# A change to a kernel

A Trainium2 kernel in raw Bass. Each change is traced through the code before it is run; then its result is given, and at the end why.

## The inputs

From the reference program:

~~~python
D_MODEL = 1024
BATCH = 1
SEQ = 512
DEPTH = 1
CHUNK = 64
N_META = 16
Q_BLOCK = 128
EPS = 1e-6
NEG_INF = -1e30
ROPE_BASE = 10000.0
FOX_HEADS = 8
FOX_HEAD_DIM = D_MODEL // (2 * FOX_HEADS)
FOX_WIDTH = FOX_HEADS * FOX_HEAD_DIM
MLA_HEADS = 8
MLA_NOPE_DIM = 64
MLA_ROPE_DIM = 32
MLA_V_DIM = D_MODEL // (2 * MLA_HEADS)
MLA_Q_RANK = D_MODEL // 4
MLA_KV_RANK = D_MODEL // 8
MLA_QK_DIM = MLA_NOPE_DIM + MLA_ROPE_DIM
MLA_WIDTH = MLA_HEADS * MLA_V_DIM
D_MIX = FOX_WIDTH + MLA_WIDTH
IN_SPLITS = (FOX_WIDTH, FOX_WIDTH, FOX_WIDTH, FOX_HEADS, FOX_WIDTH,
             MLA_Q_RANK, MLA_KV_RANK, MLA_ROPE_DIM, MLA_WIDTH)
D_IN = sum(IN_SPLITS)
CTX_LEN = 256
GRID_W = 64
D_MIX_2 = D_MODEL
HEAD_DIM = 64
ATT_HEADS = 8
ATT_KV_HEADS = 2
GQA_GROUP = ATT_HEADS // ATT_KV_HEADS
D_ATT = ATT_HEADS * HEAD_DIM
D_ATT_KV = ATT_KV_HEADS * HEAD_DIM
ATT_SCALE = HEAD_DIM ** -0.5
ROPE_THETA = 10000.0
ROPE_PAIRS = HEAD_DIM // 4
RWKV_HEADS = 8
RWKV_HEAD = 64
D_DECAY_LORA = 64
def setup_inputs(seed=0):
    out = dict(first_inputs(seed))
    for name, value in second_inputs(seed + 1).items():
        if name != "x":
            out[name + "_2"] = value
    return out
def setup_inputs(seed=0):
    import zlib
    import numpy as np
    out = dict(_drawn_inputs(seed))
    spreads = {}
    factors = {'q_norm': 4.3,
     'kv_norm': 2.828,
     'ctx_2': 4.161,
     'c_ctx_2': 3.316,
     'b_ada_2': 7.604,
     'q_gain_2': 8.0,
     'k_gain_2': 8.0,
     'decay_up_2': 8.0,
     'iclr_a0_2': 5.594,
     'iclr_up_2': 3.306,
     'k_k_2': 3.521,
     'k_a_2': 3.224,
     'lnx_g_2': 8.0,
     'lnx_b_2': 54.134,
     'ln1_b_2': 2.947,
     'ln2_b_2': 2.918}
    for name, (base, spread) in spreads.items():
        noise = np.random.default_rng([zlib.crc32(name.encode()), seed]).standard_normal(out[name].shape)
        drawn = base * np.exp(spread * noise) if base else spread * noise
        out[name] = __import__('jax').numpy.asarray(drawn.astype(out[name].dtype))
    for name, factor in factors.items():
        out[name] = (out[name] * factor).astype(out[name].dtype)
    return out
~~~

## The kernel

This version passes the check below. Parts that the changes do not touch are left out, as marked.

~~~python
from contextlib import ExitStack
import concourse.bass as bass
from concourse import mybir
F32 = mybir.dt.float32
ALU = mybir.AluOpType
ACT = mybir.ActivationFunctionType
AX = mybir.AxisListType.X
P = 128
D = 1024
KT = D // P
SEQ, META, CTX = 512, 16, 256
QT = SEQ // P
TOK2 = CTX + SEQ
# ... lines 14 to 18 left out
RING = 4
SLOT = KT * 512
BANK = 512
EPS1, LN_EPS, GN_EPS, L2_EPS = 1e-6, 1e-5, 64e-5, 1e-12
ALPHA = 2.0 ** 0.25
FOX_SCALE, MLA_SCALE, GQA_SCALE = HD ** -0.5, QK ** -0.5, HD ** -0.5
DECAY = 0.6065306597126334
NEG = -1e30
# ... lines 27 to 38 stand in the diff
                  ("mu", 14), ("w0", 8), ("a0", 8), ("k_k", 4), ("k_a", 4), ("r_k", 4), ("lnx_g", 4), ("lnx_b", 4)):
    VEC[_name] = (_at, _w)
    _at += _w
NVEC = _at
# ... lines 43 to 45 left out
LIVES = [
# ... lines 47 to 57 left out
    ("mqT", 8 * 512, MLAPREP, MLA), ("mkT", 8 * 528, MLAPREP, MLA), ("mv", 5 * 512, MLAPREP, MLA),
    ("xres", 4 * D, MLA, MOD), ("norm_post", D, MLA, MOD),
    ("ytmp", 2 * D, OUT1, MOD),
# ... lines 61 to 74 stand in the diff
    ("grow", D, OUT2, ROUTE), ("ln2", 2 * D, FINAL, FINAL), ("grow2", D, OUT2, EXPERTS),
    ("xn", 4 * D, OUT2, EXPERTS), ("h2T", 2 * D, OUT2, ROUTE), ("router", 128, OUT2, ROUTE),
    ("aff", 64, OUT2, EXPERTS), ("pos", 64, OUT2, EXPERTS),
# ... lines 78 to 82 left out
MAXF = (229344 - 16512) // 4 - RING * SLOT - 64
def place():
# ... lines 85 to 87 left out
    for tries in range(3000):
        placed, at, high = [], {}, None
        for name, size, a, b in sorted(LIVES, key=order):
            off = MAXF - size if name == "xring" else 0
            for o, s in sorted((o, s) for o, s, pa, pb in placed if not (b < pa or pb < a)):
                if off + size <= o:
                    break
                off = max(off, o + s)
# ... lines 96 to 107 left out
for _name, _n, _engines in (("cqkv", 4, "d"), ("cmeta", 1, "d"), ("fv", 4, "da"), ("fmeta", 1, "d"), ("flog", 1, "d"),
                            ("fgate", 4, "a"), ("cq", 2, "d"), ("ckv", 1, "d"), ("kr", 1, "d"), ("fq", 4, "da"), ("fk", 4, "da"), ("mgate", 4, "a")):
# ... lines 110 to 119 left out
for _ph, _name, _i, _ in JOBS:
# ... lines 121 to 144 left out
def unit_list(w):
# ... lines 146 to 150 left out
    part = {"fq": (0, 512), "fk": (512, 512), "fv": (1024, 512), "fgate": (1544, 512), "cqkv": (2056, 416),
            "mgate": (2472, 512)}
    units = []
    for name, i in PROJ1_UNITS:
        src, k, n = cols(w["w_ada_2"][0], i * 512, 512) if name == "ada" else cols(w_in, *part[name])
# ... lines 156 to 184 left out
def program(nc, w, out):
    at, top = place()
    with ExitStack() as ctx:
        arena = ctx.enter_context(nc.sbuf_tensor("arena", [P, top], F32))
        ring = ctx.enter_context(nc.sbuf_tensor("ring", [P, RING, SLOT], F32))
        PS = ctx.enter_context(nc.psum_tensor("PS", [P, 8 * BANK], F32))
        x1_dram = nc.dram_tensor("x1_scratch", (P, 4 * D), F32, kind="Internal").ap()
        sems = {}
        def sem(name):
            if name not in sems:
                sems[name] = ctx.enter_context(nc.semaphore(name))
            return sems[name]
        def stage(name):
            return sem(next(k for k, v in STAGES.items() if name in v))
        def after(name):
            return stage(name), next(v.index(name) + 1 for v in STAGES.values() if name in v)
        def T(name, lo=0, n=None, p=(0, P)):
            off, size = at[name]
# ... lines 203 to 208 stand in the diff
            return T("vec", VEC[name][0] + i, n, p)
        small_at = [0]
# ... lines 211 to 214 left out
        def bank(b, lo=0, n=BANK, p=(0, P)):
            return PS[p[0]:p[1], b * BANK + lo:b * BANK + lo + n]
# ... lines 217 to 220 left out
        def unit(i):
            _, k, n = units[i]
# ... lines 223 to 225 left out
            where = ring[:, slot, :] if slot < RING else T("xring", (slot - RING) * SLOT, SLOT)
# ... lines 227 to 238 left out
        wcs = (small(8), small(8))
# ... lines 240 to 243 left out
        block = ctx.enter_context(nc.Block())
# ... lines 245 to 252 left out
            def link(ins):
                n[0] += 1
                ins.then_inc(sem(name), 1)
                e.wait_ge(sem(name), n[0])
                return ins
# ... lines 258 to 266 left out
        def last_read(i):
            if i < U_UP:
                name, j = PROJ1_UNITS[i]
                last = (name, j) if name == "ada" else ("cmeta", 0) if name == "cqkv" else ("fmeta", 0) if name == "fv" else (name, 3)
                return sem("job_done"), [n for n, a in enumerate(JOBS) if a[1:3] == last][0] + 1
# ... lines 272 to 278 left out
            return sem("job_done"), [n for n, j in enumerate(JOBS) if j[1:3] == LAST_OF_UNIT[i]][0] + 1
        @block.sync
        def _(sp):
            sp.dma_start(C("ident"), w["consts"][:, 0:P]).then_inc(sem("ident_loaded"), 16)
# ... lines 283 to 287 left out
            for i, (src, k, n) in enumerate(units[:U_EXP]):
                if i == RING:
                    sp.dma_start(T("const", P), w["consts"][:, P:NCONST]).then_inc(sem("const_loaded"), 16)
# ... lines 291 to 295 left out
                sp.dma_start(unit(i)[:, :, 0:416] if i == UNIT_OF["cqkv"] else unit(i), src).then_inc(loaded(i)[0], 16)
            for x, (src, _, _) in enumerate(units[U_EXP:]):
# ... lines 298 to 304 left out
                sp.dma_start(unit(U_EXP + x), src).then_inc(loaded(U_EXP + x)[0], 16)
# ... lines 306 to 371 left out
        def att_pe(pe, kind):
            for i in range(PAIRS + 2):
# ... lines 374 to 395 left out
                if 1 <= i < PAIRS + 1:
                    G, qt = BASE[kind] + i - 1, (i - 1) // 4
                    nk = att_chunks(kind, qt)
                    for r in range(2):
# ... lines 400 to 404 left out
                        for c in range(nk):
                            to = bank(4 + r, c * P, P) if c < 4 else bank(6, r * 256 + (c - 4) * P, P)
                            mm = pe.transpose(to, probs[kind][:, G % 2, r, c * P:c * P + P], C("ident"))
                        mm.then_inc(sem("probs_turned"), 1)
                if i >= 2:
# ... lines 410 to 428 left out
                    for r in range(2):
                        m = 2 * p + r
                        lhs = rinv[:, m:m + 1].broadcast_to([P, 64]) if kind == "gqa" else \
# ... lines 432 to 506 left out
        def job_matmuls(pe, name, i, s):
            A, B = 2 * s, 2 * s + 1
# ... lines 509 to 538 left out
            elif name == "flog":
                pe.wait_ge(sem("slot_dve"), emptied([n for n, j in enumerate(JOBS) if j[1] == "fmeta"][0])[1])
# ... lines 541 to 611 left out
        def jobs_pe(pe, phase, before=None):
# ... lines 613 to 626 left out
        gq = T("gq").rearrange("p (t n) -> p t n", n=512)
        raw = T("raw").rearrange("p (b n) -> p b n", b=2)
# ... lines 629 to 635 stand in the diff
            rows = META if i == 4 else P
            def copy(dst, src):
                return e.activation(dst, src, ACT.Copy) if is_act else e.tensor_copy(dst, src)
            if name == "fq":
                for q in range(2):
                    src = bank(A, 0, 512, (q * 64, q * 64 + 64))
                    to = fqT[0:64, 2 * i + q, :]
# ... lines 643 to 645 left out
            if name == "fk":
                for q in range(2):
                    half = (q * 64, q * 64 + 64)
# ... lines 649 to 659 left out
            if name == "ada":
                if i >= 2:
                    e.wait_ge(sem("job_done"), 1 + [n for n, j in enumerate(JOBS) if j[1:3] == ("adac", i - 2)][0])
                return copy(T("adarow", i % 2 * 512, 512), bank(A))
            if name == "adac" and i in PERM:
                half, c = (i % 2 * 64, i % 2 * 64 + 64), i // 2 * 8
# ... lines 666 to 681 left out
            if name in ("cq", "ckv"):
                gain = T("vec", VEC["q_norm"][0] + i, 1) if name == "cq" else T("vec", VEC["kv_norm"][0], 1)
                to = cqT[:, i, :] if name == "cq" else T("ckvT")
# ... lines 685 to 707 left out
            if i >= 2:
                e.wait_ge(sem("shifted"), i - 1)
# ... lines 710 to 713 left out
        def jobs_empty(e, which, phase, after=None):
# ... lines 715 to 727 left out
        ident = C("ident")
# ... lines 729 to 750 left out
        yacc = T("yacc").rearrange("p (j c n) -> p j c n", j=4, n=64)
        lora = T("lora").rearrange("p (d n) -> p d n", d=2)
        SCAN = ("sg", "a", "P", "Ei", "Ev", "Ee", "kd", "alrt0", None, "alrt1", None, "bt", "S", "vN", "R1", "U",
                "AbT", None, "X", "XT", "Z", "AakT", "ArkT", "bkN", None)
        assert len(SCAN) == N_SCAN
        W = {n: T("scan", i * 512, 512) for i, n in enumerate(SCAN) if n}
        alrt = [T("scan", SCAN.index(f"alrt{b}") * 512, 1024).rearrange("p (a s n) -> p a s n", a=2, n=64)
                for b in range(2)]
        bkN = T("scan", SCAN.index("bkN") * 512, 1024).rearrange("p (a d m) -> p d a m", d=2, a=2)
        kkn = T("kkn")
        AbT = T("scan", SCAN.index("AbT") * 512, 1024).rearrange("p (s n) -> p s n", n=128)
        def pcol(b, d, half=0):
            return (2 * b + d) * BANK + half * 256
        def pair(b, half=0):
            return PS[:, 2 * b * BANK:(2 * b + 2) * BANK].rearrange("p (d n) -> p d n", d=2)[:, :, half * 256:
                                                                                            half * 256 + 256]
        def pair4(b, half=0):
            return PS[:, 2 * b * BANK:(2 * b + 2) * BANK].rearrange("p (d s n) -> p d s n", d=2, n=64)[
                :, :, half * 4:half * 4 + 4, :]
        def pair_wide(b, part):
            return PS[:, 2 * b * BANK:(2 * b + 2) * BANK].rearrange("p (d s n) -> p d s n", d=2, n=128)[
                :, :, :, part * 64:part * 64 + 64]
        def both(name):
            return W[name].rearrange("p (d m) -> p d m", d=2)
# ... lines 775 to 781 stand in the diff
            return 64 * (g if d == 0 else (3 - g if g < 4 else 15 - g))
        def kk_sq(j):
            return T("kksq", j * TOK2, TOK2)
        def rep2(ap, n):
            return ap.unsqueeze(1).broadcast_to([ap.shape[0], n, ap.shape[1], ap.shape[2]])
        def affine_norm(dve, link, tag, gb, ready=None):
# ... lines 788 to 798 left out
        def rk_prod(j):
            return T("scan", (4 + j) * 512, 512)
# ... lines 801 to 840 stand in the diff
                    tok = step_tok(g, d)
                    for j in range(4):
                        c = (4 * d + j) * 64
                        pe.matmul(bank(6, c, 64), lora[0:64, d, j * P:j * P + P], wal[0:64, tok:tok + 64],
                                  start=True, stop=True)
                        mm = pe.matmul(bank(7, c, 64), lora[64:128, d, j * P:j * P + P], wal[64:128, tok:tok + 64],
# ... lines 847 to 919 stand in the diff
                    pe.wait_ge(sem("rw_out"), j - 1)
                A = 3 * (j % 2)
                pe.wait_ge(sem("rk_prod"), j + 1)
                pe.matmul(bank(A + 1), C("blockones"), rk_prod(j), start=True, stop=True)
# ... lines 924 to 935 left out
        def experts_pe(pe):
            def gather(p):
                pe.wait_ge(sem("hot_ready"), p + 1)
                for half in range(2):
                    if p >= 1:
                        pe.wait_ge(sem("xin_dve" if half else "xin_act"), p)
# ... lines 942 to 1035 left out
        def rwkv_dve(dve, link):
# ... lines 1037 to 1046 left out
            def running_sums(g):
                dve.wait_ge(sem("sg_tanh"), g + 1)
                dve.tensor_scalar(W["sg"], W["sg"], 0.5, 0.5, ALU.mult, ALU.add).then_inc(sem("sg_ready"), 1)
                dve.wait_ge(sem("sg_ready"), g + 1)
                dve.tensor_tensor_scan(W["P"][:, 0:256], C("seg", 0, 256), W["sg"][:, 0:256], 0.0, ALU.mult, ALU.add)
            def other_sums(g):
                dve.tensor_tensor_scan(W["P"][:, 256:512][:, ::-1], C("seg", 256, 256)[:, ::-1],
                                       W["sg"][:, 256:512][:, ::-1], 0.0, ALU.mult, ALU.add)\
                    .then_inc(sem("p_ready"), 1)
                dve.wait_ge(sem("p_ready"), g + 1)
                dve.tensor_tensor(W["Ee"], W["P"], W["sg"], ALU.subtract).then_inc(sem("ex_ready"), 1)
# ... lines 1058 to 1072 left out
            other_sums(0)
            decayed(0)
            dve.wait_ge(sem("state_clear"), 1)
# ... lines 1076 to 1082 stand in the diff
                dve.wait_ge(sem("ak_done"), g + 1)
                ins = dve.tensor_tensor(both4("AakT"), pair_wide(1, 0), masks("strict"), ALU.mult)
                if lat:
                    ins = dve.tensor_tensor(both4("ArkT"), pair_wide(1, 1), masks("incl"), ALU.mult)
# ... lines 1087 to 1093 stand in the diff
                        if lv == 2:
                            running_sums(g + 1)
                        if lv == 3:
# ... lines 1097 to 1099 left out
                dve.wait_ge(sem("ds_done"), g + 1)
                dve.tensor_tensor(both("S"), both("S"), pair(1, 1), ALU.add).then_inc(sem("s_summed"), 1)
                dve.wait_ge(sem("s_summed"), g + 1)
                dve.wait_ge(sem("wc_ready"), g + 1)
                st = W["S"].rearrange("p (s n) -> p s n", n=64)
                dve.tensor_tensor(st, st, bc(wcs[g % 2], 64), ALU.mult).then_inc(sem("s_ready"), 1)
                if lat:
                    dve.wait_ge(sem("y_done_scan"), g - 3)
# ... lines 1108 to 1116 stand in the diff
                dve.scalar_tensor_tensor(out=rk_prod(j), in0=rT[:, j, :], scalar=T("vec", VEC["r_k"][0] + j, 1),
                                         in1=kT[:, j, CTX:TOK2], op0=ALU.mult, op1=ALU.mult)\
                    .then_inc(sem("rk_prod"), 1)
            y3 = T("yacc").rearrange("p (s n) -> p s n", n=64)
# ... lines 1121 to 1124 left out
            link(dve.tensor_tensor(sq, T("yacc"), T("yacc"), ALU.mult))
# ... lines 1126 to 1128 left out
            link(dve.reciprocal(yst, ystd))
            dve.tensor_tensor(y3, y3, bc(yst, 64), ALU.mult).then_inc(stage("yn_ready"), 1)
# ... lines 1131 to 1137 stand in the diff
        @block.tensor
        def _(pe):
# ... lines 1140 to 1209 left out
                mm.then_inc(sem("qk_turned"), 1)
# ... lines 1211 to 1231 left out
            def mixed(t):
                if t == 3:
                    pe.wait_ge(*after("gt1_ready"))
                for n in range(2):
                    if t == 0:
                        unit_wait(pe, U_OUT2 + n)
                    for k in range(KT):
                        lhs = mixT2[:, k, t * P:t * P + P] if k < 4 else rwT[:, k - 4, t * P:t * P + P]
# ... lines 1240 to 1285 left out
        def _(act):
# ... lines 1287 to 1307 left out
            def log_of_forget(name, i):
                if (name, i) == ("fv", 1):
                    act.wait_ge(sem("slot_dve"), emptied([n for n, j in enumerate(JOBS) if j[1] == "cmeta"][0])[1])
# ... lines 1311 to 1373 left out
            for t in range(6):
                act.wait_ge(sem("qk_turned"), t + 1)
                b = t % 2
                half = t // 3 * 64
# ... lines 1378 to 1386 left out
            act.wait_ge(sem("shifted"), 14)
            act.activation(gl[:, 0:512], gl[:, 0:512], ACT.Sigmoid).then_inc(sem("wal_ready"), 1)
            act.activation(wal[0:64, :], wal[0:64, :], ACT.Tanh).then_inc(sem("wal_ready"), 1)
# ... lines 1390 to 1392 left out
            def rates(g):
# ... lines 1394 to 1396 left out
                act.activation(W["sg"], W["sg"], ACT.Tanh, scale=0.5).then_inc(sem("sg_tanh"), 1)
                act.activation(W["a"], W["a"], ACT.Tanh, scale=0.5).then_inc(sem("a_tanh"), 1)
# ... lines 1399 to 1404 left out
            def decays(g):
                act.wait_ge(sem("p_ready"), g + 1)
                act.activation(W["Ev"], W["P"], ACT.Exp, scale=DECAY).then_inc(sem("ev_ready"), 1)
                act.activation(W["Ei"], W["P"], ACT.Exp, scale=-DECAY).then_inc(sem("ei_ready"), 1)
            def decays_before(g):
                act.wait_ge(sem("ex_ready"), g + 1)
                act.activation(W["Ee"], W["Ee"], ACT.Exp, scale=-DECAY).then_inc(sem("e_ready"), 1)
# ... lines 1412 to 1416 left out
            for g in range(12):
# ... lines 1418 to 1421 left out
                act.wait_ge(sem("x0_masked"), g + 1)
                act.activation(both("vN"), pair(2, 1), ACT.Copy).then_inc(sem("vn_ready"), 1)
                act.wait_ge(sem("rows_done"), g + 1)
                for d in range(2):
                    act.activation(bkN[:, d], bank(6 + d).rearrange("p (a m) -> p a m", a=2), ACT.Copy)\
                        .then_inc(sem("rows_ready"), 1)
                    if d == 0:
                        act.wait_ge(sem("xt_done"), 6 * g + 1)
                        act.activation(both("XT"), pair(2, 0), ACT.Copy).then_inc(sem("xt_ready"), 1)
                for lv in range(1, 6):
                    if lv < 5:
                        act.wait_ge(sem("x_done"), 4 * g + lv)
                        act.activation(both("X"), pair(1, 0), ACT.Copy).then_inc(sem("x_ready"), 1)
                    act.wait_ge(sem("xt_done"), 6 * g + lv + 1)
                    act.activation(both("XT"), pair(2, 0), ACT.Copy).then_inc(sem("xt_ready"), 1)
# ... lines 1437 to 1440 left out
                    if lv == 3:
                        act.wait_ge(sem("r1_done"), g + 1)
                        act.activation(both("R1"), pair(3, 0), ACT.Copy).then_inc(sem("r1_ready"), 1)
# ... lines 1444 to 1447 left out
                act.wait_ge(sem("u_done"), g + 1)
                act.activation(both("U"), pair(0, 1), ACT.Copy).then_inc(sem("u_ready"), 1)
# ... lines 1450 to 1457 left out
            act.dma_start(T("ln1"), w["ln1"].broadcast_to([P, 2 * D])).then_inc(sem("ln1_loaded"), 16)
# ... lines 1459 to 1461 left out
            act.activation(T("grow"), PS[:, 6 * BANK:8 * BANK], ACT.Copy).then_inc(stage("gt1_ready"), 1)
# ... lines 1463 to 1479 left out
            act.activation(T("grow2"), PS[:, 2 * BANK:4 * BANK], ACT.Copy).then_inc(stage("gt2_ready"), 1)
# ... lines 1481 to 1512 left out
            act.dma_start(T("ln2"), w["ln2"].broadcast_to([P, 2 * D])).then_inc(sem("ln2_loaded"), 16)
# ... lines 1514 to 1519 left out
        def _(dve):
# ... lines 1521 to 1539 left out
            qcos = C("qcos").rearrange("p (t n) -> p t n", n=16)
            qsin = C("qsin").rearrange("p (t n) -> p t n", n=16)
# ... lines 1542 to 1561 left out
            def forget_sums(name, i):
# ... lines 1563 to 1573 left out
                if name == "flog":
                    dve.wait_ge(sem("slot_dve"), emptied([n for n, j in enumerate(JOBS) if j[1] == "flog"][0])[1])
# ... lines 1576 to 1607 left out
            def rope_q(name, i):
                dve.wait_ge(sem("slot_dve"), emptied([n for n, j in enumerate(JOBS) if j[1:3] == (name, i)][0])[1])
# ... lines 1610 to 1654 left out
            dve.wait_ge(sem("slot_act"), emptied([n for n, j in enumerate(JOBS) if j[1:3] == ("gq", 3)][0])[1])
# ... lines 1656 to 1665 left out
            acos = C("acos").rearrange("p (t a n) -> p t a n", t=4, a=2)
            asin = C("asin").rearrange("p (t a n) -> p t a n", t=4, a=2)
# ... lines 1668 to 1671 left out
                ins = dve.tensor_tensor(k, k, rep(T("gains", 64, 64), 2), ALU.mult)
# ... lines 1673 to 1682 left out
                link(dve.tensor_tensor(q, q, rep(T("gains", 0, 64), 8), ALU.mult))
# ... lines 1684 to 1694 left out
            for i in range(14):
# ... lines 1696 to 1698 left out
                dve.wait_ge(sem("nbr_ready"), i + 1)
                r, nb = raw[:, i % 2, :], nbr[:, i % 2, :]
                link(dve.scalar_tensor_tensor(out=nb[:, lo:770], in0=nb[:, lo:770], scalar=0.5,
                                              in1=r[:, lo + 1:771], op0=ALU.mult, op1=ALU.subtract))
                mu = T("vec", VEC["mu"][0] + i, 1)
                if i < 4:
                    dl, dc = rT[:, i, :], None
# ... lines 1706 to 1718 stand in the diff
                    dve.wait_ge(sem("gains_loaded"), 16)
                if 2 <= i < 8:
                    head_tile(i - 2)
                if 4 <= i < 8:
                    j = i - 4
                    dve.wait_ge(sem("shifted"), i + 1)
                    link(dve.tensor_scalar(kkT[:, j, :], kT[:, j, :], T("vec", VEC["k_k"][0] + j, 1), None, ALU.mult))
                    dve.tensor_tensor(kk_sq(j), kkT[:, j, :], kkT[:, j, :], ALU.mult).then_inc(sem("kksq_ready"), 1)
                if i == 12:
                    dve.wait_ge(sem("slot_act"), emptied([n for n, j in enumerate(JOBS) if j[1] == "kksum"][0])[1])
                    link(dve.tensor_scalar(kkn[0:8, :], kkn[0:8, :], L2_EPS, None, ALU.max))
                    dve.reciprocal(kkn[0:8, :], kkn[0:8, :]).then_inc(stage("kkn_ready"), 1)
            def normed_keys(j):
                dve.wait_ge(sem("kk_spread"), j + 1)
                A = (4 + 2 * (j % 2)) * BANK
                dve.tensor_tensor(kkT[:, j, :], kkT[:, j, :], PS[:, A:A + TOK2], ALU.mult).then_inc(sem("kk_ready"), 1)
# ... lines 1735 to 1739 left out
                dve.wait_ge(sem("qk_turned"), t + 1)
# ... lines 1741 to 1834 left out
            def scatter_add(p):
                for t in range(4):
                    for n in range(2):
# ... lines 1838 to 1841 left out
                        to = x2[:, t, n * 512:n * 512 + 512]
                        dve.tensor_tensor(to, to, bank(6 + i % 2), ALU.add).then_inc(sem("added"), 1)
# ... lines 1844 to 1869 left out
        def _(pool):
# ... lines 1871 to 1897 left out
            pool.dma_start(T("norm_post"), w["norm_post"].broadcast_to([P, D])).then_inc(sem("npost_loaded"), 16)
# ... lines 1899 to 1907 left out
            pool.dma_start(T("gains"), w["gains"].broadcast_to([P, 128])).then_inc(sem("gains_loaded"), 16)
            pool.memset(T("raw"), 0.0).then_inc(sem("raw_clear"), 1)
            for i in range(14):
                lo = 258 if (i < 4 or i == 13) else 0
                pool.wait_ge(sem("raw_ready"), i + 1)
                if i >= 2:
                    pool.wait_ge(sem("shifted"), i - 1)
                r = raw[:, i % 2, :]
                pool.tensor_tensor(nbr[:, i % 2, lo:770], r[:, lo:770], r[:, lo + 2:772], ALU.add)\
                    .then_inc(sem("nbr_ready"), 1)
            pool.wait_ge(sem("gains_loaded"), 16)
# ... lines 1919 to 1926 stand in the diff
            def factors(g):
                pool.wait_ge(sem("a_tanh"), g + 1)
                pool.tensor_scalar(W["bt"], W["a"], 0.5, 0.5, ALU.mult, ALU.add).then_inc(sem("pool_chain"), 1)
# ... lines 1930 to 1934 left out
                    ins = pool.tensor_tensor(by("bt", d), by("bt", d), kkT[:, :, tok:tok + 64], ALU.mult)
# ... lines 1936 to 1939 left out
                    ins = pool.tensor_tensor(by("kd", d), by("kd", d), kT[:, :, tok:tok + 64], ALU.mult)
                ins.then_inc(sem("pool_chain"), 1)
                pool.wait_ge(sem("ev_ready"), g + 1)
                pool.wait_ge(sem("pool_chain"), 3 * g + 3)
                pool.tensor_tensor(W["bt"], W["bt"], W["Ev"], ALU.mult)
# ... lines 1945 to 1951 stand in the diff
            factors(0)
            for g in range(12):
                if g >= 4:
                    pool.wait_ge(sem("at_ready"), g + 1)
                    arb = AbT.rearrange("p (d j) n -> p d j n", d=2)[:, :, :, 64:128]
# ... lines 1957 to 1970 stand in the diff
    c["causal"][:] = np.where(n128 > p, NEG, 0)
    inv = (np.float32(10000.0) ** (-np.arange(0, ROPE, 2, dtype=np.float32) / np.float32(ROPE))).astype(np.float32)
    for t in range(5):
        for first, cos, sin in ((0, "mcos", "msin"), (META, "qcos", "qsin")):
# ... lines 1975 to 1981 left out
    for t in range(4):
        posn = np.arange(P) + t * P
        for a, q in enumerate((posn // 64, posn % 64)):
            ang = (q.astype(np.float32)[:, None] * inv[None, :]).astype(np.float32)
            c["acos"][:, t * 32 + a * 16:t * 32 + a * 16 + 16] = np.cos(ang)
# ... lines 1987 to 2004 stand in the diff
    c["ident2"][:] = s == n64
    for j in range(4):
        for q in range(2):
            c["headsum"][q * 64:q * 64 + 64, j * 8 + 2 * j + q] = 1
            c["headspread"][2 * j + q, j * P + q * 64:j * P + q * 64 + 64] = 1
# ... lines 2010 to 2016 stand in the diff
    for i in range(4):
        rows[i, 0:SEQ] = np.where(np.arange(SEQ) // CH == 2 * i, NEG, 0)
        rows[i, SEQ + META:] = np.arange(SEQ) // CH == 2 * i + 1
# ... lines 2020 to 2026 left out
        lo, n = VEC[name]
# ... lines 2028 to 2063 left out
~~~

## The check

Each version is built for the chip and then run in the instruction-level simulator with its race detector on. The run must end, and the outputs must be finite and agree with the reference within bounds. A version can fail by a data race, a semaphore race, a deadlock, NaN or inf, wrong values, a read of memory that it has not written, or a refusal by the build. The simulator fills memory that was never written with NaN and refuses most reads of bytes that still belong to an earlier tile.

## Change 1, to the kernel above

~~~diff
--- before.py
+++ after.py
@@ -27,12 +27,18 @@
 CONST = {}
 _at = 0
 for _name, _w in (("ident", 128), ("causal", 128), ("mcos", 80), ("msin", 80),
-                  ("qcos", 64), ("qsin", 64), ("acos", 128), ("asin", 128), ("strict", 128), ("incl", 128),
-                  ("pair0", 128), ("level", 128), ("levelT", 6 * 128), ("ident2", 64), ("seg", 512), ("headsum", 32),
+                  ("qcos", 64), ("qsin", 64), ("acos", 128), ("asin", 128),
+                  ("ident2", 64), ("headsum", 32),
                   ("headspread", 512), ("slot", 64), ("blockones", 128), ("groupsum", 2)):
     CONST[_name] = (_at, _w)
     _at += _w
 NCONST = _at
+SCANC = {}
+_at = 0
+for _name, _w in (("strict", 256), ("incl", 256), ("pair0", 256), ("levelT", 5 * 256), ("seg", 512)):
+    SCANC[_name] = (_at, _w)
+    _at += _w
+NSCANC = _at
 VEC = {}
 _at = 0
 for _name, _w in (("norm_pre", 8), ("q_norm", 2), ("kv_norm", 1), ("b_f", 1), ("cvec", 16), ("b_ada", 48),
@@ -61,14 +67,14 @@
     ("mod", 96, PROJ1, FINAL), ("csil", 256, LOAD, PROJ1), ("adarow", 2 * 512, PROJ1, PROJ1), ("ctx", 2 * D, MLA, MOD), ("lnx", 6 * D, OUT1, MOD),
     ("hT", KT * TOK2, OUT1, PROJ2),
     ("gq", 4 * 512, OUT1, QTURN), ("gkv", 6 * 256, OUT1, GQA), ("gsq", 512, PROJ2, QTURN),
-    ("gtmp", 2 * 256, PROJ2, PROJ2), ("gains", 128, PROJ2, PROJ2),
+    ("gtmp", 2 * 256, PROJ2, QTURN), ("gains", 128, PROJ2, QTURN),
     ("gqT", 8 * 512, QTURN, GQA), ("gkT", TOK2, QTURN, GQA),
-    ("raw", 2 * 772, PROJ2, PROJ2), ("nbr", 2 * 770, PROJ2, PROJ2),
+    ("raw", 2 * 772, PROJ2, QTURN), ("nbr", 2 * 770, PROJ2, QTURN),
     ("rT", 4 * SEQ, PROJ2, RWPOST), ("kT", 4 * TOK2, PROJ2, RWPOST), ("vT", 4 * TOK2, PROJ2, RWPOST),
     ("wal", TOK2, PROJ2, RWKV), ("gl", TOK2, PROJ2, RWPOST),
     ("mixT2", 4 * 512, GQA, ROUTE),
     ("kkT", 4 * TOK2, PROJ2, RWKV), ("kksq", 4 * TOK2, PROJ2, PROJ2), ("kkn", TOK2, PROJ2, QTURN),
-    ("lora", 2 * 512, GQA, RWKV), ("gateup", 512, GQA, RWPOST),
+    ("lora", 2 * 512, GQA, RWKV), ("gateup", 512, GQA, RWPOST), ("scanc", NSCANC, GQA, RWKV),
     ("yacc", 4 * 512, RWKV, RWPOST), ("scan", N_SCAN * 512, RWKV, RWPOST), ("rwT", 4 * 512, RWPOST, ROUTE),
 ] + [
     ("x2", 4 * D, OUT2, FINAL), ("ln1", 2 * D, OUT2, ROUTE),
@@ -203,6 +209,9 @@
             assert lo + (size - lo if n is None else n) <= size, name
             return arena[p[0]:p[1], off + lo:off + (size if n is None else lo + n)]
         def C(name, lo=0, n=None, p=(0, P)):
+            if name in SCANC:
+                off, size = SCANC[name]
+                return T("scanc", off + lo, size - lo if n is None else n, p)
             off, size = CONST[name]
             return T("const", off + lo, size - lo if n is None else n, p)
         def V(name, i, n=1, p=(0, P)):
@@ -629,7 +638,7 @@
         nbr = T("nbr").rearrange("p (b n) -> p b n", b=2)
         rT = T("rT").rearrange("p (j t) -> p j t", t=SEQ)
         kT = T("kT").rearrange("p (j t) -> p j t", t=TOK2)
-        vT = T("vT").rearrange("p (j t) -> p j t", t=TOK2)
+        vT = T("vT").rearrange("p (c j n) -> p j c n", j=4, n=64)
         wal, gl = T("wal"), T("gl")
         def job_empty(e, is_act, name, i, s):
             A, B = 2 * s, 2 * s + 1
@@ -775,7 +784,7 @@
         def both4(name):
             return W[name].rearrange("p (d j n) -> p d j n", d=2, n=64)
         def masks(name, i=0):
-            return C(name, i * 128, 128).rearrange("p (d n) -> p d n", d=2).unsqueeze(2).broadcast_to([P, 2, 4, 64])
+            return C(name, i * 256, 256).rearrange("p (s n) -> p s n", n=64).unsqueeze(1).broadcast_to([P, 2, 4, 64])
         def by(name, d):
             return W[name][:, d * 256:d * 256 + 256].rearrange("p (j n) -> p j n", n=64)
         def step_tok(g, d):
@@ -801,40 +810,72 @@
         def kk_sq_all(n):
             return T("scan", 0, n)
         def rwkv_pe(pe):
-            pe.wait_ge(sem("lora_loaded"), 32)
-            HOME, AWAY = 0, 1
-            def side(d, q, where):
-                return q if where == HOME or d == 0 else 1 - q
-            def op(x):
-                return lambda d, j, i: x[i * 64:i * 64 + 64, d * 256 + j * 64:d * 256 + j * 64 + 64]
+            pe.wait_ge(sem("lora_loaded"), 48)
+            A, B = "parity of the head", "parity of the pair"
+            CORNERS = ((0, 0, 0), (0, 1, 1), (1, 1, 0), (1, 0, 1), (0, 0, 1), (0, 1, 0), (1, 1, 1), (1, 0, 0))
+            def half_other(where, j, q):
+                return (q, j % 2) if where == A else (j % 2, q)
+            def heads(frm, to):
+                for j2 in range(2):
+                    for r, c, d in CORNERS:
+                        if frm != to:
+                            q, jj = (r, c) if frm == A else (c, r)
+                        else:
+                            q, jj, d = c, r, (c + d + r) % 2
+                        yield 2 * j2 + jj, q, d
+            def whole(x, where):
+                def block(d, j, q):
+                    i, o = half_other(where, j, q)
+                    s = 4 * d + j // 2 * 2 + o
+                    return x[i * 64:i * 64 + 64, s * 64:s * 64 + 64]
+                return block
+            def split(x, where, width=64, part=0):
+                def block(d, j, q):
+                    i, o = half_other(where, j, q)
+                    lo = (4 * o + 2 * d + j // 2) * width + part * 64
+                    return x[i * 64:i * 64 + 64, lo:lo + 64]
+                return block
             def al_of(g):
-                return lambda d, j, i: alrt[g % 2][i * 64:i * 64 + 64, 0, 4 * d + j, :]
+                return lambda d, j, q: alrt[g % 2][q * 64:q * 64 + 64, 0, 4 * d + j, :]
             def rt_of(g):
-                return lambda d, j, i: alrt[g % 2][i * 64:i * 64 + 64, 1, 4 * d + j, :]
+                return lambda d, j, q: alrt[g % 2][q * 64:q * 64 + 64, 1, 4 * d + j, :]
             def ab_part(a):
-                return lambda d, j, i: AbT[i * 64:i * 64 + 64, 4 * d + j, a * 64:a * 64 + 64]
-            def eye(d, j, i):
-                return C("ident2", 0, 64, (i * 64, i * 64 + 64))
-            def product(b, half, to, *terms, clear="each"):
-                for j in range(4):
-                    for n, (lhs, rhs, at) in enumerate(terms):
-                        for q in range(2):
-                            for d in range(2):
-                                i, o = side(d, q, at), side(d, q, to)
-                                lo = pcol(b, d, half) + j * 64
-                                mm = pe.matmul(PS[o * 64:o * 64 + 64, lo:lo + 64], lhs(d, j, i), rhs(d, j, i),
-                                               start=(n == 0 and (clear == "each" or clear == "bank" and j == 0)),
-                                               stop=(n == len(terms) - 1), skip_group_check=(clear != "each"))
+                return split(T("scan", SCAN.index("AbT") * 512, 1024), B, 128, a)
+            def product(b, half, frm, to, lhs, rhs, clear="each", by_direction=False):
+                begun = set()
+                for j, q, d in heads(frm, to):
+                    i, o = half_other(to, j, q)
+                    at, s = (d, j // 2 * 2 + o) if by_direction else (o, 2 * d + j // 2)
+                    lo = pcol(b, at, half) + s * 64
+                    mm = pe.matmul(PS[i * 64:i * 64 + 64, lo:lo + 64], lhs(d, j, q), rhs(d, j, q),
+                                   start=clear == "each" or clear == "bank" and (at, i) not in begun,
+                                   stop=True, skip_group_check=(clear != "each"))
+                    begun.add((at, i))
                 return mm
+            def turned(b, half, src):
+                for d in range(2):
+                    for j2 in range(2):
+                        lo = pcol(b, d, half) + j2 * P
+                        mm = pe.matmul(PS[:, lo:lo + P], src(d, j2), ident, is_transpose=True, start=(j2 == 0), stop=True,
+                                       skip_group_check=True)
+                return mm
+            def opened(b, half, x):
+                for q in range(2):
+                    lo = pcol(b, q, half)
+                    mm = pe.matmul(PS[:, lo:lo + 256], ident, x.rearrange("p (s q n) -> p q s n", q=2, n=64)[:, q],
+                                   start=True, stop=True, skip_group_check=True)
+                return mm
+            def pairs_of(x):
+                return lambda d, j2: x[:, d * 256 + j2 * P:d * 256 + j2 * P + P]
+            def values_of(g):
+                return lambda d, j2: T("vT", step_tok(g, d) * 4 + j2 * P, P)
             def two_products(b, lhs, g):
                 n = 2 if g >= 4 else 1
-                for j in range(4):
-                    for q in range(2):
-                        for d in range(2):
-                            o = side(d, q, AWAY)
-                            lo = (2 * b + d) * BANK + j * 128
-                            mm = pe.matmul(PS[o * 64:o * 64 + 64, lo:lo + 64 * n], op(W[lhs])(d, j, q),
-                                           alrt[g % 2][q * 64:q * 64 + 64, 0:n, 4 * d + j, :], start=True, stop=True)
+                for j, q, d in heads(A, B):
+                    i, o = half_other(B, j, q)
+                    lo = (2 * b + o) * BANK + (2 * d + j // 2) * 128
+                    mm = pe.matmul(PS[i * 64:i * 64 + 64, lo:lo + 64 * n], whole(W[lhs], A)(d, j, q),
+                                   alrt[g % 2][q * 64:q * 64 + 64, 0:n, 4 * d + j, :], start=True, stop=True)
                 return mm
             def lora_products(g):
                 for d in range(2):
@@ -847,73 +888,71 @@
                                        start=True, stop=True)
                 mm.then_inc(sem("lora_done"), 1)
             lora_products(0)
-            bN_op = op(T("scan", SCAN.index("bkN") * 512, 512))
-            kN_op = op(T("scan", SCAN.index("bkN") * 512 + 512, 512))
+            def row_op(a):
+                return whole(T("scan", SCAN.index("bkN") * 512 + a * 512, 512), B)
             for g in range(12):
                 lat = g >= 4
                 pe.wait_ge(sem("rt_ready"), g + 1)
                 pe.wait_ge(sem("eb_ready"), g + 1)
                 two_products(0, "bt", g).then_inc(sem("ab_done"), 1)
-                product(2, 0, AWAY, (al_of(g), op(W["bt"]), HOME))
-                product(2, 1, AWAY, (lambda d, j, i: vT[i * 64:i * 64 + 64, j, step_tok(g, d):step_tok(g, d) + 64], eye,
-                                     HOME)).then_inc(sem("an_done"), 1)
+                turned(2, 1, values_of(g))
+                product(2, 0, A, B, al_of(g), whole(W["bt"], A)).then_inc(sem("an_done"), 1)
                 pe.wait_ge(sem("z_in"), g + 1)
                 if g > 4:
                     pe.wait_ge(sem("y_added"), 2 * (g - 4))
-                product(3, 0, AWAY, (op(W["bt"]), eye, HOME))
-                product(3, 1, AWAY, (op(W["kd"]), eye, HOME)).then_inc(sem("rows_done"), 1)
+                turned(3, 0, pairs_of(W["bt"]))
+                turned(3, 1, pairs_of(W["kd"])).then_inc(sem("rows_done"), 1)
                 if g:
                     pe.wait_ge(sem("s_summed"), g)
                 two_products(1, "kd", g).then_inc(sem("ak_done"), 1)
                 pe.wait_ge(sem("x0_ready"), g + 1)
                 pe.wait_ge(sem("vn_ready"), g + 1)
-                product(2, 0, HOME, (op(W["X"]), eye, AWAY), clear="bank").then_inc(sem("xt_done"), 1)
+                turned(2, 0, pairs_of(W["X"])).then_inc(sem("xt_done"), 1)
                 pe.wait_ge(sem("at_ready"), g + 1)
                 for lv in range(1, 6):
                     if lv > 1:
                         pe.wait_ge(sem("x_ready"), 4 * g + lv - 1)
-                    product(0, 0, HOME, (ab_part(0), op(W["X"]), AWAY)).then_inc(sem("z_done"), 1)
+                    product(0, 0, B, A, ab_part(0), (whole if lv == 1 else split)(W["X"], B)).then_inc(sem("z_done"), 1)
                     if lv == 1:
                         if g < 11:
                             pe.wait_ge(sem("rows_ready"), 2 * g + 2)
                             lora_products(g + 1)
                         pe.wait_ge(sem("ak_ready"), g + 1)
-                        pe.wait_ge(sem("xt_ready"), 6 * g + 1)
-                        product(1, 0, AWAY, (op(W["XT"]), eye, HOME), clear="bank")
+                        opened(1, 0, W["X"])
                     if lv == 2:
                         if g < 11:
                             pe.wait_ge(sem("z_in"), g + 2)
                         else:
                             pe.wait_ge(sem("rows_ready"), 2 * g + 2)
-                        product(3, 0, HOME, (op(W["AakT"]), op(W["vN"]), AWAY), clear="bank")\
+                        product(3, 0, B, A, split(W["AakT"], B), whole(W["vN"], B), clear="bank")\
                             .then_inc(sem("r1_begun"), 1)
                     if lv == 3:
                         pe.wait_ge(sem("r1_begun"), g + 1)
                         if g:
                             pe.wait_ge(sem("s_ready"), g)
-                        product(3, 0, HOME, (al_of(g), op(W["S"]), HOME), clear="no").then_inc(sem("r1_done"), 1)
+                        product(3, 0, A, A, al_of(g), split(W["S"], A), clear="no").then_inc(sem("r1_done"), 1)
                     if lv == 5:
-                        product(1, 1, HOME, (kN_op, op(W["vN"]), AWAY), clear="bank")
+                        product(1, 1, B, A, row_op(1), whole(W["vN"], B), clear="bank")
                         if lat:
                             pe.wait_ge(sem("r1_ready"), g + 1)
-                            product(3, 1, HOME, (rt_of(g), op(W["S"]), HOME), clear="bank")
+                            product(3, 1, A, A, rt_of(g), split(W["S"], A), clear="bank")
                     pe.wait_ge(sem("z_ready"), 5 * g + lv)
                     pe.wait_ge(sem("xt_ready"), 6 * g + lv)
                     if lv < 5:
-                        product(1, 0, AWAY, (op(W["XT"]), op(W["Z"]), HOME), clear="no")\
+                        product(1, 0, A, B, whole(W["XT"], A), split(W["Z"], A), clear="no")\
                             .then_inc(sem("x_done"), 1)
-                    product(2, 0, HOME, (op(W["Z"]), op(W["XT"]), HOME), clear="no")\
+                    product(2, 0, A, A, split(W["Z"], A), whole(W["XT"], A), clear="no", by_direction=True)\
                         .then_inc(sem("xt_done"), 1)
                 pe.wait_ge(sem("xt_ready"), 6 * g + 6)
                 pe.wait_ge(sem("r1_ready"), g + 1)
-                product(0, 1, AWAY, (op(W["XT"]), op(W["R1"]), HOME)).then_inc(sem("u_done"), 1)
+                product(0, 1, A, B, whole(W["XT"], A), split(W["R1"], A)).then_inc(sem("u_done"), 1)
                 if lat:
-                    product(3, 1, HOME, (op(W["ArkT"]), op(W["vN"]), AWAY), clear="no")
+                    product(3, 1, B, A, split(W["ArkT"], B), whole(W["vN"], B), clear="no")
                     pe.wait_ge(sem("arb_ready"), g - 3)
                 pe.wait_ge(sem("u_ready"), g + 1)
-                product(1, 1, HOME, (bN_op, op(W["U"]), AWAY), clear="no").then_inc(sem("ds_done"), 1)
+                product(1, 1, B, A, row_op(0), split(W["U"], B), clear="no").then_inc(sem("ds_done"), 1)
                 if lat:
-                    product(3, 1, HOME, (ab_part(1), op(W["U"]), AWAY), clear="no").then_inc(sem("y_done_scan"), 1)
+                    product(3, 1, B, A, ab_part(1), split(W["U"], B), clear="no").then_inc(sem("y_done_scan"), 1)
             pe.wait_ge(sem("gate_loaded"), 16)
             for j in range(4):
                 if j >= 2:
@@ -1076,7 +1115,7 @@
             for g in range(12):
                 lat = g >= 4
                 dve.wait_ge(sem("an_done"), g + 1)
-                dve.tensor_tensor(both4("X"), pair4(2), masks("pair0"), ALU.mult).then_inc(sem("x0_masked"), 1)
+                dve.tensor_tensor(W["X"].rearrange("p (s q n) -> p q s n", q=2, n=64), pair4(2), masks("pair0"), ALU.mult).then_inc(sem("x0_masked"), 1)
                 dve.wait_ge(sem("x0_masked"), g + 1)
                 x = W["X"].rearrange("p (s n) -> p s n", n=64)
                 dve.tensor_tensor(x, x, rep(C("ident2"), 8), ALU.add).then_inc(sem("x0_ready"), 1)
@@ -1087,7 +1126,7 @@
                 ins.then_inc(sem("ak_ready"), 1)
                 for lv in range(1, 6):
                     dve.wait_ge(sem("z_done"), 5 * g + lv)
-                    dve.tensor_tensor(both4("Z"), pair4(0), masks("levelT", lv), ALU.mult).then_inc(sem("z_ready"), 1)
+                    dve.tensor_tensor(both4("Z"), pair4(0), masks("levelT", lv - 1), ALU.mult).then_inc(sem("z_ready"), 1)
                     if g < 11:
                         if lv == 1:
                             add_offsets(g + 1)
@@ -1108,9 +1147,9 @@
                     for d in range(2):
                         if g > 4 or d:
                             dve.wait_ge(sem("y_added"), 2 * (g - 4) + d)
-                        y = yacc[:, :, (step_tok(g, d) - CTX) // 64, :]
-                        dve.tensor_tensor(y, y, PS[:, pcol(3, d, 1):pcol(3, d, 1) + 256]
-                                          .rearrange("p (j n) -> p j n", n=64), ALU.add).then_inc(sem("y_added"), 1)
+                        y = yacc[:, :, (step_tok(g, d) - CTX) // 64, :].rearrange("p (s o) n -> p o s n", o=2)
+                        dve.tensor_tensor(y, y, pair4(3, 1)[:, :, 2 * d:2 * d + 2, :], ALU.add)\
+                            .then_inc(sem("y_added"), 1)
             dve.wait_ge(sem("s_ready"), 12)
             dve.wait_ge(sem("y_added"), 16)
             for j in range(4):
@@ -1131,7 +1170,8 @@
             for j in range(4):
                 A = 3 * (j % 2)
                 dve.wait_ge(sem("rw_cols"), j + 1)
-                link(dve.tensor_tensor(W["U"], vT[:, j, CTX:TOK2], bank(A + 1), ALU.mult))
+                link(dve.tensor_tensor(W["U"].rearrange("p (c n) -> p c n", n=64), vT[:, j, 4:12, :],
+                                       bank(A + 1).rearrange("p (c n) -> p c n", n=64), ALU.mult))
                 dve.wait_ge(sem("yn_affine"), j + 1)
                 link(dve.tensor_tensor(rwT[:, j, :], rwT[:, j, :], W["U"], ALU.add))
                 dve.tensor_tensor(rwT[:, j, :], rwT[:, j, :], bank(A + 2), ALU.mult).then_inc(sem("rw_out"), 1)
@@ -1706,13 +1746,16 @@
                 elif i == 13:
                     dl, dc = gl[:, 0:512], None
                 else:
-                    dst = kT[:, i - 4, :] if i < 8 else vT[:, i - 8, :] if i < 12 else wal
+                    dst = kT[:, i - 4, :] if i < 8 else wal
                     dl, dc = dst[:, CTX:TOK2], dst[:, 0:CTX]
+                nb_c, nb_l, r_c, r_l = nb[:, 0:256], nb[:, 258:770], r[:, 1:257], r[:, 259:771]
+                if 8 <= i < 12:
+                    dl, dc = vT[:, i - 8, 4:12, :], vT[:, i - 8, 0:4, :]
+                    nb_c, nb_l, r_c, r_l = (x.rearrange("p (c n) -> p c n", n=64) for x in (nb_c, nb_l, r_c, r_l))
                 if dc is not None:
-                    dve.scalar_tensor_tensor(out=dc, in0=nb[:, 0:256], scalar=mu, in1=r[:, 1:257], op0=ALU.mult,
-                                             op1=ALU.add)
-                dve.scalar_tensor_tensor(out=dl, in0=nb[:, 258:770], scalar=mu, in1=r[:, 259:771], op0=ALU.mult,
-                                         op1=ALU.add).then_inc(sem("shifted"), 1)
+                    dve.scalar_tensor_tensor(out=dc, in0=nb_c, scalar=mu, in1=r_c, op0=ALU.mult, op1=ALU.add)
+                dve.scalar_tensor_tensor(out=dl, in0=nb_l, scalar=mu, in1=r_l, op0=ALU.mult, op1=ALU.add)\
+                    .then_inc(sem("shifted"), 1)
                 if i == 1:
                     dve.wait_ge(*after("gstd_ready"))
                     link(dve.reciprocal(grs, gstd))
@@ -1919,8 +1962,9 @@
             phase_end(pool)
             pool.dma_start(lora[0:64], w["decay_up_2"][0].rearrange("d k n -> k d n")).then_inc(sem("lora_loaded"), 16)
             pool.dma_start(lora[64:128], w["iclr_up_2"][0].rearrange("d k n -> k d n")).then_inc(sem("lora_loaded"), 16)
+            pool.dma_start(T("scanc"), w["consts"][:, NCONST:NCONST + NSCANC]).then_inc(sem("lora_loaded"), 16)
             pool.dma_start(T("gateup"), w["gate_up_2"][0]).then_inc(sem("gate_loaded"), 16)
-            pool.wait_ge(sem("lora_loaded"), 32)
+            pool.wait_ge(sem("lora_loaded"), 48)
             pool.wait_ge(sem("gate_loaded"), 16)
             phase_end(pool)
             ka = T("vec", VEC["k_a"][0], 4)
@@ -1945,7 +1989,8 @@
                 pool.tensor_tensor(W["kd"], W["kd"], W["Ev"], ALU.mult).then_inc(sem("eb_ready"), 1)
                 pool.wait_ge(sem("ei_ready"), g + 1)
                 for d in range(2):
-                    ins = pool.tensor_copy(wcs[g % 2][:, 4 * d:4 * d + 4], by("Ei", d)[:, :, 63 if d == 0 else 0])
+                    ins = pool.tensor_copy(wcs[g % 2].rearrange("p (o d s) -> p d s o", o=2, d=2)[:, d],
+                                           by("Ei", d)[:, :, 63 if d == 0 else 0].rearrange("p (s o) -> p s o", o=2))
                 ins.then_inc(sem("wc_ready"), 1)
             pool.memset(T("yacc"), 0.0)
             pool.memset(W["S"], 0.0).then_inc(sem("state_clear"), 1)
@@ -1957,14 +2002,14 @@
                     pool.tensor_tensor(arb, arb, masks("incl"), ALU.mult).then_inc(sem("arb_ready"), 1)
                 if g < 11:
                     factors(g + 1)
-            pool.wait_ge(sem("lora_loaded"), 32)
+            pool.wait_ge(sem("lora_loaded"), 48)
             pool.wait_ge(sem("gate_loaded"), 16)
             phase_end(pool)
             phase_end(pool)
             phase_end(pool)
 def constants():
     import numpy as np
-    c = {n: np.zeros((P, wd), np.float32) for n, (_, wd) in CONST.items()}
+    c = {n: np.zeros((P, wd), np.float32) for n, (_, wd) in list(CONST.items()) + list(SCANC.items())}
     p = np.arange(P)[:, None]
     n128, n64 = np.arange(P)[None, :], np.arange(64)[None, :]
     c["ident"][:] = p == n128
@@ -1987,18 +2032,16 @@
             c["asin"][:, t * 32 + a * 16:t * 32 + a * 16 + 16] = np.sin(ang)
     s = p % 64
     for d in range(2):
-        lo, o = slice(d * 64, d * 64 + 64), n64
+        lo, o = slice(d * 128, d * 128 + 128), np.arange(128)[None, :] % 64
         before = (s < o) if d == 0 else (s > o)
         c["strict"][:, lo] = before
         c["incl"][:, lo] = before | (s == o)
         c["pair0"][:, lo] = (s // 2 == o // 2) & ((s > o) if d == 0 else (s < o))
-        for lv in range(6):
+        for lv in range(1, 6):
             b = 2 ** lv
-            lvl = slice(lv * 128 + d * 64, lv * 128 + d * 64 + 64)
+            lvl = slice(lv * 256 - 256 + d * 128, lv * 256 - 128 + d * 128)
             block = (s // (2 * b) == o // (2 * b)) & (s // b != o // b)
             c["levelT"][:, lvl] = block & ((s > o) if d == 0 else (s < o))
-            if lv == 0:
-                c["level"][:, lvl] = block & before
         seg = np.ones((4, 64))
         seg[:, 0 if d == 0 else 63] = 0
         c["seg"][:, d * 256:d * 256 + 256] = seg.reshape(1, 256)
@@ -2010,7 +2053,7 @@
     c["slot"][:] = n64 + 1
     c["groupsum"][:] = p % 32 == np.arange(2)[None, :]
     c["blockones"][:] = p // 64 == n128 // 64
-    return np.concatenate([c[n] for n in CONST], 1)
+    return np.concatenate([c[n] for n in list(CONST) + list(SCANC)], 1)
 def chunk_rows():
     import numpy as np
     rows = np.zeros((4, SEQ + SEQ + META), np.float32)
~~~

### Trace

1. Hunks in order.
 - CONST drops six tables; SCANC holds strict, incl, pair0 (256 each), levelT (5*256) and seg (512), so NSCANC = 768 + 1280 + 512 = 2560.
 - LIVES: `gtmp`, `gains`, `raw`, `nbr` last to QTURN; new `scanc`, GQA to RWKV.
 - `C` routes SCANC names to `scanc`.
 - `vT` becomes (c j n).
 - `masks` becomes (any, slot, n).
 - `rwkv_pe`: new block layouts, `heads`, `turned`, `opened`; banks 0-7.
 - DVE: X0 layout, levelT index, y addition, final vT product, vT writers.
 - Pool: scanc load, `lora_loaded` 48, `wcs` order.
 - `constants()` and its concatenation.

2. Constants. `T("const", P)` covers the rest of a buffer that is to follow NCONST, and its source is `w["consts"][:, P:NCONST]`; the new concatenation puts SCANC at NCONST, where `w["consts"][:, NCONST:NCONST + NSCANC]` reads. levelT for lv=1 fills 0..255 and lv=5 fills 1024..1279; `masks("levelT", lv - 1)` asks for (lv-1)*256. These agree.

3. Who writes `scanc` before DVE reads seg? Pool issues three DMAs of 16 on `lora_loaded`, waits for 48, then calls `phase_end(pool)`. Readers run in RWKV, after that barrier, as `lora` does; PE also waits for 48. Only the total of 48 is awaited in the printed lines, so no partial count is ambiguous. The bodies of `phase_end` are left out. The space total cannot be formed: much of LIVES is left out.

4. Layouts. With head (j,q), A means half q, other j%2; B means half j%2, other q. `whole` A gives slot 4d+j. `whole` B gives 4d + 2*(j//2) + q. `split` gives 4*other + 2d + j//2. For j=3, q=0, d=1: whole A is half 0, slot 7; whole B is half 1, slot 6; split A is half 0, slot 7; split B is half 1, slot 3.

5. Values. `step_tok(g, d) * 4 + j2 * P`: at g=0, d=0 it starts at 0; at g=4, d=1 the token is 704, offset 2816, and j2=1 ends at 3072 = 4*TOK2, in bounds. The block has rows q*64+channel and columns jj*64+token; transposed, it has rows jj*64+token and columns q*64+channel, which is whole B. `both("vN")` copies d-major, and products read `whole(W["vN"], B)`. The vT writers fill chunks 4:12 and 0:4 with [P,8,64] and [P,4,64] operands, both cut from matching 512 and 256 runs. The final product uses `vT[:, j, 4:12, :]`, 512 elements against the rearranged bank. Agreed.

6. bt and kd rows. `turned(3, 0, ...)` and `turned(3, 1, ...)` put d in banks 6+d, halves 0 and 1. ACT copies `bank(6 + d)` as (a m) into bkN (a d m); `row_op(a)` reads a*512 plus whole B. Agreed.

7. X. `product(2, 0, A, B, ...)` writes bank 4+q, slot 2d+j2. DVE's output view (s q n) to (q s n) lands at 2s+q = 4d+2*j2+q, whole B. The mask's slots 0,1 are direction 0 and 2,3 direction 1, matching 2d+j2. lv=1 reads `whole`. `opened` copies view q into bank 2+q, slot 2d+j2, so ACT's later copy makes X split B, and lv>1 reads `split`. ACT's first X write waits `x_done`, incremented after `opened` on PE.

 The removed `xt_ready` wait before the opening protected W["XT"], which is no longer read there. X itself is covered by `x0_ready`, banks 2 and 3 by `ak_ready`, and `xt_ready` 6g+1 is still awaited before the first XT product.

8. XT. `turned(2, 0, pairs_of(W["X"]))` gives rows q, columns jj: whole A in banks 4+d. Later `product(2, 0, A, A, ..., clear="no", by_direction=True)` uses bank d, slot 2*(j//2)+j%2 = j. The addition needs written bits. `start=(j2 == 0)` clears a bank once; j2=1 has no start, so the first block keeps its bits. The Trainium skill's PSUM page says an fp32 transpose does set the bits (the exception is bf16/fp8 outputs), so all 256 columns are set and the add happens. The fp32 operands keep this case out of that exception.

9. Do other starts destroy an open sum?
 - Banks 2,3: `opened` starts, four X additions for lv=1..4, then lv=5 clears for (1,1); no X product follows.
 - Banks 6,7: lora at lv=1, R1 cleared at lv=2 and added at lv=3; (3,1) cleared at lv=5 after `r1_ready`, then ArkT and ArbT add. `begun` yields one start per (bank, half).
 - Banks 4,5: (2,1) is turned before the starting (2,0) product, which clears bits, not data.
 None is lost.

10. Row tiles in one bank × quadrant. The PSUM page warns that two TensorE writes from different row tiles there collide. In A to B, row = q and bank = q; in B to A, row = j%2 and bank = j%2. So each bank has one row tile. In A to A, row and output half are both q, so each quadrant has one row tile.

 Changes of kind: R1 goes from B to A to A to A behind `r1_begun`, g+1. (3,1) goes from A to A to B to A behind `xt_ready` 6g+6, which follows an XT product issued later, and matmuls complete in order. Lora keeps row 0 in bank 6, row 1 in bank 7, and the `z_in` wait or the row waits separate them.

 There is also a full 128-row matmul followed at once by 64-row tiles: `turned(2, 1, ...)` then `product(2, 0, ...)`, and `opened` then the first X product. The full one occupies every row group, so a later tile shares its sub-arrays, and the measured collision concerns row tiles of one tiling mode. The skill does not say how mixed sizes are treated; a small doubt stays.

11. A to A puts both row tiles in one bank, in different halves, adjacent in order. Those are different quadrants, which the page measured clean between engines; for TensorE row tiles it measured one bank × quadrant as the error. A slight doubt remains here too, since the quoted guide speaks of the bank.

12. State. `product(1, 1, B, A, ...)` writes bank j%2, slot 2d+j2, so `both("S") + pair(1, 1)` leaves S split A, as `split(W["S"], A)` reads. The multiplier order must be (o d s): `wcs` is written through (o d s) to (d s o), from Ei's j = 2s+o. Agreed. R1 copies (3,0) to split A, Z copies to split A, U copies (0,1) to split B; AakT, ArkT and AbT are bank q, slot 2d+j2, split B. The copy that fills AbT is left out, but a straight bank-order copy has that form, and the `arb` mask matches it.

13. Y. Banks o, slots 2d..2d+1 give [P,2,2,64]; yacc is split with j = 2s+o. The addition for d=1 waits `y_added` 2(g-4)+1. PE waits 2(g-4) before reusing banks 6,7: at g=5 that is 2, at g=11 it is 14; DVE's end is 16. DVE operands keep one PSUM input and three free dims.

14. Python names. `A, B` are strings, yet the tail of `rwkv_pe` sets `A = 3 * (j % 2)`, rebinding what `half_other` sees. Would any product run after it? The rebinding lies after the g loop, and `heads` is consumed inside each call, so no layout is affected. `heads` covers all eight (r,c,d); (c+d+r)%2 is a bijection in d.

15. Weighing: every layout chain traced closes, and waits cover the moved reads. The riskiest new access is the accumulation onto the fp32 transpose in banks 4 and 5, closed by `start=(j2 == 0)` together with the set bits. Remaining doubts are placement, mixed row-tile sizes, and left-out lines. The forecast is that the version passes.

Verdict before the run: it passes the check (chance of passing: 71 in 100).

### Result

The version passed the check. It also gave the right result on a Trainium2 chip.

## Why change 1 passed

A near version failed with a data race:

~~~text
RaceCondition: Single-core race (core 0)
WRITE(arena) without proper synchronization with prior op READ(arena) which is Pool instruction #68, but this WRITE is only synchronized with Pool instructions through #66.
Prior Instruction I-14899 :  PL TensorTensor wait:S[shifted]>=12 out=[dt.float32@arena_set+21380:[[36760, 128], [1, 512]]] in=[dt.float32@arena_set+6790:[[36760, 128], [1, 512]], dt.float32@arena_set+6792:[[36760, 128], [1, 512]]] op=AluOpType.add  update:S[nbr_ready]++1
Current Instruction I-11166 : ACT Activation wait:S[qk_turned]>=1 out=[dt.float32@arena_set+6784:[[36760, 64], [1, 128]]] in=[dt.float32@PS_set:[[4096, 64], [1, 128]], 0, 1, 0] func=ActivationFunctionType.Copy 
~~~

From that version to this one:

~~~diff
--- before.py
+++ after.py
@@ -68,7 +68,7 @@
     ("hT", KT * TOK2, OUT1, PROJ2),
     ("gq", 4 * 512, OUT1, QTURN), ("gkv", 6 * 256, OUT1, GQA), ("gsq", 512, PROJ2, QTURN),
-    ("gtmp", 2 * 256, PROJ2, PROJ2), ("gains", 128, PROJ2, PROJ2),
+    ("gtmp", 2 * 256, PROJ2, QTURN), ("gains", 128, PROJ2, QTURN),
     ("gqT", 8 * 512, QTURN, GQA), ("gkT", TOK2, QTURN, GQA),
-    ("raw", 2 * 772, PROJ2, PROJ2), ("nbr", 2 * 770, PROJ2, PROJ2),
+    ("raw", 2 * 772, PROJ2, QTURN), ("nbr", 2 * 770, PROJ2, QTURN),
     ("rT", 4 * SEQ, PROJ2, RWPOST), ("kT", 4 * TOK2, PROJ2, RWPOST), ("vT", 4 * TOK2, PROJ2, RWPOST),
     ("wal", TOK2, PROJ2, RWKV), ("gl", TOK2, PROJ2, RWPOST),
~~~

The easiest place to break is the placement. Pool is still reading `raw` while ACT already writes its turned tiles. In `place()`, `if not (b < pa or pb < a)` keeps two buffers apart only when their phases overlap.

The near version ended `raw` and `nbr` at PROJ2, so a QTURN buffer could take `raw`'s bytes. The message shows Pool's add with `wait:S[shifted]>=12`, which is i=13 of `for i in range(14)`. It reads 512 elements from 6790. From `lo` = 258 and slot 1 (772 + 258 = 1030), `raw` starts at 5760 and ends before 7304. ACT, after `qk_turned` reached 1, writes 128 elements from 6784, inside that range. The output is likely `gkT`, since six turns of 128 make TOK2.

ACT's `act.wait_ge(sem("shifted"), 14)` comes only after the `qk_turned` loop, so it orders nothing here. `("raw", 2 * 772, PROJ2, QTURN)` makes the lives overlap and separates the bytes. The rule comes from the code, and the race from the message.

The kernel before the change also had PROJ2 there. Likely its offsets did not collide, and resizing the tables moved them; those offsets are not printed.

The trace in hindsight. The forecast rested on steps 4 to 13, which close the layouts, the accumulation and the waits. The trace missed the near version's risk: step 1 lists "`gtmp`, `gains`, `raw`, `nbr` last to QTURN" and no later step asks what that extension prevents. Step 15 names the transposed accumulation as riskiest instead.

The numbers recount: NSCANC 2560, vT end 3072, PE wait 14 at g=11. The pass in the simulator and the right result on the chip settle step 10's mixed row-tile sizes and step 11's two halves of one bank for this kernel. Steps 2, 3, 10 and 12 lean in part on left-out lines: the size of `const`, `phase_end`, the setter of `z_in`, and the copy that fills AbT.

To carry over. When a change resizes or adds buffers in an arena placed by phase lifetimes, check for each buffer that its declared last phase covers the slowest engine's last read, since another engine may already be writing next-phase buffers.
